# A change to a kernel

A Trainium2 kernel in Tile. Each change is traced through the code before it is run; then its result is given, and at the end why.

## The inputs

From the reference program:

~~~python
D_MODEL = 1024
BATCH = 1
SEQ = 256
DEPTH = 2
N_MIXERS = 2
SSM_EXPAND = 2
D_INNER = SSM_EXPAND * D_MODEL
HEAD_DIM = 64
N_SSM_HEADS = D_INNER // HEAD_DIM
N_GROUPS = 4
HEADS_PER_GROUP = N_SSM_HEADS // N_GROUPS
D_STATE = 128
SSM_CONV = 4
CONV_DIM = D_INNER + 2 * N_GROUPS * D_STATE
IN_PROJ_DIM = 2 * D_INNER + 2 * N_GROUPS * D_STATE + N_SSM_HEADS
CHUNK = 128
CF_KERNEL = 31
N_MEM = 256
XA_HEADS = 4
XA_HEAD_DIM = D_MODEL // XA_HEADS
D_FF = 2816
FFN_CONV = 3
EPS = 1e-6
kernel_name = "hybrid_ssd_conformer_memxattn_convffn"
_first_inputs = setup_inputs
_narrow_inputs = setup_inputs
~~~

The reference program's inputs, by name, type and shape:

~~~text
x: float32 [1, 256, 1024]
mem: float32 [1, 256, 1024]
norm_g: float32 [2, 6, 1024]
ssm_in_w: float32 [1, 1024, 5152]
ssm_conv_w: float32 [1, 4, 3072]
ssm_conv_b: float32 [1, 3072]
ssm_dt_bias: float32 [1, 32]
ssm_A_log: float32 [1, 32]
ssm_D: float32 [1, 32]
ssm_norm_g: float32 [1, 2048]
ssm_out_w: float32 [1, 2048, 1024]
cf_pw1_w: float32 [1, 1024, 2048]
cf_pw1_b: float32 [1, 2048]
cf_dw_w: float32 [1, 31, 1024]
cf_dw_b: float32 [1, 1024]
cf_ln_g: float32 [1, 1024]
cf_ln_b: float32 [1, 1024]
cf_pw2_w: float32 [1, 1024, 1024]
cf_pw2_b: float32 [1, 1024]
xa_mem_g: float32 [2, 1024]
xa_q_w: float32 [2, 1024, 1024]
xa_kv_w: float32 [2, 1024, 2048]
xa_o_w: float32 [2, 1024, 1024]
ffn_in_w: float32 [2, 1024, 5632]
ffn_conv_w: float32 [2, 3, 5632]
ffn_conv_b: float32 [2, 5632]
ffn_out_w: float32 [2, 2816, 1024]
~~~

## The kernel

This version passes the check below.

~~~python
from contextlib import ExitStack
import concourse.bass as bass
import concourse.tile as tile
from concourse import mybir
from concourse.masks import make_identity
from concourse._compat import with_exitstack
F32 = mybir.dt.float32
F32R = mybir.dt.float32r
BF16 = mybir.dt.bfloat16
AF = mybir.ActivationFunctionType
ALU = mybir.AluOpType
AX = mybir.AxisListType
PSUM = bass.MemoryType.PSUM
DRAM = bass.MemoryType.DRAM
P = 128
D = 1024
KT = D // P
T = 256
TT = T // P
DIN = 2048
NH = 32
HD = 64
G = 4
HG = 8
DS = 128
CK = 31
XH = 4
DFF = 2816
FT = DFF // P
EPS = 1e-6
U = 1024
_COLS = [
    ("sconv_w", 4 * 24), ("sconv_b", 24), ("snorm", 16), ("sD", 16),
    ("pw1_b", 16), ("dw_w", 8 * CK), ("dw_b", 8), ("ln_g", 8), ("ln_b", 8),
    ("fconv_w", 2 * 44 * 3), ("fconv_b", 2 * 44),
]
_OFF = {}
_n = 0
for _name, _w in _COLS:
    _OFF[_name] = _n
    _n += _w
NPP = _n
def _plan():
    p = [("B", i) for i in range(G)] + [("C", i) for i in range(G)]
    for i in range(16):
        p += [("xs", i), ("z", i)]
    def run(name, a, b):
        p.extend((name, i) for i in range(a, b))
    run("sout", 0, 16)
    run("k0", 0, 8)
    run("v0", 0, 8)
    run("q0", 0, 8)
    run("o0", 0, 8)
    run("k1", 0, 3)
    run("fi0", 0, 2 * FT)
    run("fo0", 0, FT)
    run("k1", 3, 6)
    run("k1", 6, 8)
    run("v1", 0, 2)
    run("pw1", 0, 2)
    run("v1", 2, 3)
    run("pw1", 2, 3)
    run("v1", 3, 4)
    run("pw1", 3, 16)
    run("v1", 4, 6)
    run("pw2", 0, 8)
    run("v1", 6, 8)
    run("q1", 0, 8)
    run("o1", 0, 8)
    run("fi1", 0, 2 * FT)
    run("fo1", 0, FT)
    return p
PLAN = _plan()
NU = len(PLAN)
NB = 6
NRAW = 4
PLAIN = ("pw1",)
AHEAD = 1
WARM0 = 24
ORDER0 = "x00 x01 g00 g01 x10 x11".split()
WARM2 = 20
NPOOL = 12
PETAPS = {7: [NPOOL] + list(range(CK - 10, CK))}
NEAR = 7
DEFER = ("a1",)
FORCE = {7: 3, 6: 4}
HOLD = 4
@with_exitstack
def trunk_kernel(ctx: ExitStack, tc: tile.TileContext, x, mem, ws, wdt, pp, hp, gains, memg, pw2b, out):
    nc = tc.nc
    cpool = ctx.enter_context(tc.tile_pool(name="cpool", bufs=1))
    stream = ctx.enter_context(tc.tile_pool(name="stream", bufs=NB))
    big = ctx.enter_context(tc.tile_pool(name="big", bufs=6))
    gpool = ctx.enter_context(tc.tile_pool(name="gpool", bufs=2))
    small = ctx.enter_context(tc.tile_pool(name="small", bufs=4))
    dram = ctx.enter_context(tc.tile_pool(name="dram", bufs=1, space=DRAM))
    ps_mm = ctx.enter_context(tc.tile_pool(name="ps_mm", bufs=4, space=PSUM))
    ps_acc = ctx.enter_context(tc.tile_pool(name="ps_acc", bufs=4, space=PSUM))
    def pmm(name):
        return ps_mm.tile([P, 512], F32, tag="mm", name=name)
    def pacc(name):
        return ps_acc.tile([P, 512], F32, tag="acc", name=name)
    def big_r(name):
        return big.tile([P, 4096], F32R, tag="big", name=name)
    def big_f(name):
        return big.tile([P, 4096], F32, tag="big", name=name)
    xt = [cpool.tile([P, D], F32, tag=f"x{t}", name=f"x{t}") for t in range(TT)]
    gq = {}
    gq["00"] = gpool.tile([P, D], F32, tag="gain", name="g_00")
    for what in ORDER0:
        h = slice(int(what[2]) * 512, int(what[2]) * 512 + 512)
        if what[0] == "g":
            nc.sync.dma_start(out=gq["00"][:, h], in_=gains[0, 0, h].partition_broadcast(P))
        else:
            t = int(what[1])
            nc.sync.dma_start(out=xt[t][:, h], in_=x[t * P : (t + 1) * P, h])
    consts = cpool.tile([P, 8], F32, tag="consts", name="consts")
    nhalf, ones = consts[:, 0:7], consts[:, 7:8]
    nc.gpsimd.memset(nhalf, -0.5)
    nc.gpsimd.memset(ones, 1.0)
    def load_gain(key, row, after=None):
        g_t = gpool.tile([P, D], F32, tag="gain", name=f"g_{key}")
        if after is not None:
            nc.gpsimd.tensor_copy(out=g_t[:, 0:1], in_=after)
        nc.sync.dma_start(out=g_t, in_=row.partition_broadcast(P))
        gq[key] = g_t
    hp_t = cpool.tile([P, 2 * NH], F32, tag="hp", name="hp_t")
    nc.sync.dma_start(out=hp_t, in_=hp.partition_broadcast(P))
    wdt_t = stream.tile([P, U], F32, tag="raw", name="wdt_t", bufs=NRAW)[:, : KT * NH].rearrange("p (k c) -> p k c", k=KT)
    nc.sync.dma_start(out=wdt_t, in_=wdt)
    ppt = cpool.tile([P, NPP], F32, tag="pp", name="ppt")
    def col(name, i):
        o = _OFF[name] + i
        return ppt[:, o : o + 1]
    ident = cpool.tile([P, P], F32, tag="ident", name="ident")
    tri = cpool.tile([P, P], F32, tag="tri", name="tri")
    with tc.high_priority():
        nc.vector.memset(tri, 1.0)
        nc.gpsimd.affine_select(out=tri, in_=tri, pattern=[[1, P]], compare_op=ALU.is_ge, fill=0.0, base=0, channel_multiplier=-1)
        make_identity(nc, ident)
    trs = cpool.tile([P, P], F32, tag="trs", name="trs")
    nc.vector.tensor_scalar(out=trs, in0=tri, scalar1=-1.0, scalar2=1.0, op0=ALU.mult, op1=ALU.add)
    junk = cpool.tile([P, D], BF16, tag="junk", name="junk")
    raws, halves = {}, {}
    state = {"raw": 0, "split": 0, "use": 0, "first": False, "behind": ()}
    def need_raw(i):
        while state["raw"] <= min(i, NU - 1):
            j = state["raw"]
            r = stream.tile([P, U], F32, tag="raw", name=f"raw{j}", bufs=NRAW)
            nc.sync.dma_start(out=r, in_=ws[j])
            raws[j] = r
            state["raw"] += 1
    need_raw(1)
    nc.sync.dma_start(out=ppt, in_=pp)
    def need_split(i, into=None):
        while state["split"] <= min(i, NU - 1):
            j = state["split"]
            need_raw(j)
            r = raws.pop(j)
            if PLAN[j][0] in PLAIN:
                halves[j] = (r,)
                state["split"] += 1
                continue
            if into is not None:
                hi, lo = into
                r = r.rearrange("p (t c) -> p t c", t=2)
            else:
                hi = stream.tile([P, U], F32R, tag="hi", name=f"hi{j}")
                lo = stream.tile([P, U], F32R, tag="lo", name=f"lo{j}")
            with ExitStack() as es:
                for ins in state["behind"]:
                    es.enter_context(tc.issue_after(ins.ins))
                state["behind"] = ()
                if state["first"]:
                    es.enter_context(tc.high_priority())
                split_to(hi, lo, r)
            halves[j] = (hi, lo)
            state["split"] += 1
    kept = {}
    def keep(name, idx, into=None):
        kept[name, idx] = take(name, idx, 0, into)
    def take(name, idx, ahead=AHEAD, into=None):
        if (name, idx) in kept:
            return kept.pop((name, idx))
        j = state["use"]
        assert PLAN[j] == (name, idx), (PLAN[j], name, idx)
        need_split(j + ahead, into)
        need_raw(j + AHEAD + NRAW)
        state["use"] += 1
        return halves.pop(j)
    def fm_plain(name, idx, act):
        ps = pmm(f"ps_{name}_{idx}")[:, :T]
        w = take(name, idx)[0].rearrange("p (k c) -> p k c", k=KT)
        for k in range(KT):
            nc.tensor.matmul(ps, lhsT=w[:, k], rhs=act[:, k], start=(k == 0), stop=(k == KT - 1))
        tick()
        return ps
    def fm_tile(hl_, act, o):
        hi, lo = (a.rearrange("p (k c) -> p k c", k=KT) for a in hl_)
        ah, al = act
        for k in range(KT):
            nc.tensor.matmul(o, lhsT=hi[:, k], rhs=al[:, k], start=(k == 0), stop=False)
            nc.tensor.matmul(o, lhsT=hi[:, k], rhs=ah[:, k], start=False, stop=False)
            state["mm"] = nc.tensor.matmul(o, lhsT=lo[:, k], rhs=ah[:, k], start=False, stop=(k == KT - 1))
    def fm(name, idx, act):
        ps = pmm(f"ps_{name}_{idx}")[:, :T]
        fm_tile(take(name, idx), act, ps)
        tick()
        return ps
    def tm_part(hl_, k, act, accs, t, first, last, hs=(0, 1)):
        hi, lo = hl_
        ah, al = act
        tok = slice(t * P, (t + 1) * P)
        sa, sl = ah(k)[:, tok], al(k)[:, tok]
        for h in hs:
            o = accs[t][h]
            cs = slice(h * 512, (h + 1) * 512)
            nc.tensor.matmul(o, lhsT=sl, rhs=hi[:, cs], start=first, stop=False)
            nc.tensor.matmul(o, lhsT=sa, rhs=lo[:, cs], start=False, stop=False)
            nc.tensor.matmul(o, lhsT=sa, rhs=hi[:, cs], start=False, stop=last)
    def tm(name, n, act, done, hold=HOLD):
        accs = [[pacc(f"a_{name}_{t}_{h}") for h in range(2)] for t in range(TT)]
        for i in range(n - hold):
            u = take(name, i)
            for t in range(TT):
                tm_part(u, i, act, accs, t, i == 0, i == n - 1)
            tick()
        tail = []
        for t in range(TT):
            if t == 0:
                for i in range(n - hold, n):
                    tail.append(take(name, i))
                    tm_part(tail[i - n + hold], i, act, accs, t, i == 0, i == n - 1)
            else:
                for h in range(2):
                    for i in range(n - hold, n):
                        tm_part(tail[i - n + hold], i, act, accs, t, i == 0, i == n - 1, (h,))
                        if i % 2:
                            tick()
            done(t, accs[t])
    clock = {"now": 0, "made": 0}
    pending = []
    def later(n, fn, *args):
        clock["made"] += 1
        pending.append((clock["now"] + n, clock["made"], fn, args))
    def tick():
        clock["now"] += 1
        run_due(clock["now"])
    def run_due(until):
        while True:
            due = sorted(((e[0], e[1], e) for e in pending if e[0] <= until), key=lambda z: z[:2])
            if not due:
                return
            e = due[0][2]
            pending.remove(e)
            e[2](*e[3])
    def rsqrt_col(o, a):
        nc.gpsimd.tensor_tensor(out=o, in0=a, in1=nhalf[:, : a.shape[-1]], op=ALU.pow)
    def split_to(hi, lo, src):
        return (
            nc.scalar.copy(out=hi, in_=src),
            nc.vector.tensor_tensor(out=lo, in0=src, in1=hi, op=ALU.subtract),
        )
    def hl_views(tile_r):
        v = tile_r.rearrange("p (s k c) -> p s k c", s=2, k=KT)
        return v[:, 0], v[:, 1]
    def warm(n, name):
        ps = pmm(f"warm_{name}")
        for _ in range(n):
            nc.tensor.transpose(out=ps[:, :P], in_=ident, identity=ident)
    def square_sum(src, name):
        ss = small.tile([P, 2], F32, tag="ss", name=f"ss_{name}")
        for h in range(2):
            nc.scalar.activation(out=junk[:, h * 512 : (h + 1) * 512], in_=src[h], func=AF.Square, scale=1.0 / 32.0, accum_out=ss[:, h : h + 1])
        return ss
    def halves_of(a):
        return a if isinstance(a, list) else [a[:, h * 512 : (h + 1) * 512] for h in range(2)]
    def mean_rsqrt(src, name, tag="rstd", bufs=4):
        ss = square_sum(halves_of(src), name)
        r = small.tile([P, 1], F32, tag=tag, name=f"r_{name}", bufs=bufs)
        nc.vector.tensor_scalar(out=r, in0=ss[:, 0:1], scalar1=ss[:, 1:2], scalar2=EPS, op0=ALU.add, op1=ALU.add)
        rsqrt_col(r, r)
        return r
    def norm(src, gain, name, xn=None):
        r = mean_rsqrt(src, name)
        if xn is None:
            xn = gpool.tile([P, D], F32, tag="xn", name=f"xn_{name}")
        for o, i, g in zip(halves_of(xn), halves_of(src), halves_of(gain)):
            state["normed"] = nc.vector.scalar_tensor_tensor(out=o, in0=i, scalar=r, in1=g, op0=ALU.mult, op1=ALU.mult)
        return xn
    def scaled(xn, src, gain, name):
        with tc.high_priority():
            for o, i, g in zip(halves_of(xn), halves_of(src), halves_of(gain)):
                nc.vector.tensor_tensor(out=o, in0=i, in1=g, op=ALU.mult)
            r = mean_rsqrt(src, name)
            dr = small.tile([P, P], F32, tag="dr", name=f"dr_{name}", bufs=2)
            state["normed"] = nc.vector.tensor_scalar(out=dr, in0=ident, scalar1=r, scalar2=None, op0=ALU.mult)
        return xn, dr
    def turn(xn, hl_, t, name):
        dr = None
        if isinstance(xn, tuple):
            xn, dr = xn
        tok = slice(t * P, (t + 1) * P)
        for h in range(2):
            pt = pmm(f"pt_{name}_{h}")
            for k in range(4):
                o, i = pt[:, k * P : (k + 1) * P], xn[:, h * 512 + k * P : h * 512 + (k + 1) * P]
                if dr is None:
                    nc.tensor.transpose(out=o, in_=i, identity=ident)
                else:
                    nc.tensor.matmul(o, lhsT=i, rhs=dr, start=True, stop=True)
            ksl = slice(4 * h, 4 * h + 4)
            if not isinstance(hl_, (tuple, list)):
                half = pt.rearrange("p (k c) -> p k c", k=4)
                last = (nc.scalar.copy(out=hl_[:, ksl, tok], in_=half),)
                continue
            last = split_to(hl_[0][:, ksl, tok], hl_[1][:, ksl, tok], pt.rearrange("p (k c) -> p k c", k=4))
        return last
    def post(t, f, gain, name, r1=None, bias=None, store=False):
        if bias is not None:
            for o, b in zip(f, halves_of(bias)):
                nc.vector.tensor_tensor(out=o, in0=o, in1=b, op=ALU.add)
        fg = gpool.tile([P, D], F32, tag="xn", name=f"fg_{name}_{t}")
        ss = square_sum(f, f"p{name}_{t}")
        times = [(o, i, g) for o, i, g in zip(halves_of(fg), f, halves_of(gain))]
        def fg_half(h):
            o, i, g = times[h]
            nc.vector.tensor_tensor(out=o, in0=i, in1=g, op=ALU.mult)
        fg_half(0)
        r = small.tile([P, 1], F32, tag="rstd", name=f"pr_{name}_{t}")
        if r1 is None:
            nc.vector.tensor_scalar(out=r, in0=ss[:, 0:1], scalar1=ss[:, 1:2], scalar2=EPS, op0=ALU.add, op1=ALU.add)
            rsqrt_col(r, r)
            fg_half(1)
        else:
            nc.vector.tensor_scalar(out=r, in0=ss[:, 0:1], scalar1=ss[:, 1:2], scalar2=r1, op0=ALU.add, op1=ALU.mult)
            nc.vector.tensor_scalar(out=r, in0=r, scalar1=r1, scalar2=EPS, op0=ALU.mult, op1=ALU.add)
            rsqrt_col(r, r)
            fg_half(1)
            nc.vector.tensor_tensor(out=r, in0=r, in1=r1, op=ALU.mult)
        for h, (o, xh) in enumerate(zip(halves_of(fg), halves_of(xt[t]))):
            nc.vector.scalar_tensor_tensor(out=xh, in0=o, scalar=r, in1=xh, op0=ALU.mult, op1=ALU.add)
            if store:
                nc.sync.dma_start(out=out[t * P : (t + 1) * P, h * 512 : (h + 1) * 512], in_=xh)
        return fg
    class Step:
        def __init__(self, name, gains_, attn=False, bare=False, **kw):
            self.name, self.gains, self.kw, self.xn, self.attn, self.r = name, gains_, kw, [], attn, []
            self.bare = bare
            self.r1 = kw.pop("r1", None)
        def done(self, t, accs):
            r1 = None if self.r1 is None else self.r1[:, t : t + 1]
            with tc.high_priority():
                xn = post(t, accs, gq[self.gains[0]], self.name, r1=r1, **self.kw)
                if self.attn:
                    for o, i, g in zip(halves_of(xn), halves_of(xt[t]), halves_of(gq[self.gains[1]])):
                        state["normed"] = nc.vector.tensor_tensor(out=o, in0=i, in1=g, op=ALU.mult)
                elif not self.bare:
                    norm(xt[t], gq[self.gains[1]], f"{self.name}_{t}", xn)
                else:
                    xn = scaled(xn, xt[t], gq[self.gains[1]], f"{self.name}_{t}")
                self.xn.append(xn)
            if self.attn:
                self.r.append(mean_rsqrt(xt[t], f"{self.name}_{t}", tag="ra", bufs=2))
        def start(self, fills, hl_):
            for f in fills[:1]:
                f()
            with tc.high_priority(), ExitStack() as es:
                if self.name in DEFER:
                    es.enter_context(tc.issue_after(state["normed"].ins))
                turn(self.xn[0], hl_, 0, f"{self.name}_0")
            for f in fills[1:]:
                f()
            with tc.high_priority():
                if self.bare:
                    warm(WARM2, self.name)
                state["behind"] = turn(self.xn[1], hl_, 1, f"{self.name}_1")
    hs = hl_views(big_r("hT_s"))
    with tc.high_priority():
        warm(WARM0, "s0")
        xns = []
        for t in range(TT):
            with ExitStack() as es:
                if t:
                    es.enter_context(tc.issue_after(state["normed"].ins))
                xns.append(scaled(gpool.tile([P, D], F32, tag="xn", name=f"xg_{t}"), xt[t], gq["00"], f"s_{t}"))
        for t in range(TT):
            last = turn(xns[t], hs, t, f"s_{t}")
    state["behind"] = last
    def cut(tile_, *widths):
        o, got = 0, []
        for w in widths:
            got.append(tile_[:, o : o + w])
            o += w
        assert o <= 4096, o
        return got
    BT, CT, Btok, dtv, csn, dta, wend, tmpa, tmpb, tmpc, cv2, *sl1 = cut(
        big_f("sc1"), G * T, G * T, G * P, 64, 64, 64, 32, 64, 64, 64, T, *[P] * 6)
    BT, CT, Btok = (a.rearrange("p (g c) -> p g c", g=G) for a in (BT, CT, Btok))
    mt0, *xs_slots = cut(big_f("sc2"), 2560, *[T] * 6)
    mt1, *sl3 = cut(big_f("sc3"), 2560, *[T] * 6)
    mt_slots = [mt0, mt1]
    xd_slots = xs_slots[4:6] + sl3[0:1]
    sz_slots, cv_slots = sl3[1:4], sl3[4:6] + [cv2]
    xw_slots, prev_slots = sl1[0:3], sl1[3:6]
    dtr, csr = xs_slots[3][: 2 * NH], xs_slots[2][:64, :P]
    dthl = stream.tile([P, U], F32R, tag="hi", name="dthl")[:, : KT * 2 * NH].rearrange("p (k c) -> p k c", k=KT)
    split_to(dthl[:, :, :NH], dthl[:, :, NH:], wdt_t)
    pdt = pmm("pdt")[:, :T]
    for k in range(KT):
        if k:
            nc.tensor.matmul(pdt[:NH], lhsT=dthl[:, k, :NH], rhs=hs[1][:, k], start=False, stop=False)
        nc.tensor.matmul(pdt[: 2 * NH], lhsT=dthl[:, k], rhs=hs[0][:, k], start=(k == 0), stop=(k == KT - 1))
        if not k:
            nc.tensor.matmul(pdt[:NH], lhsT=dthl[:, k, :NH], rhs=hs[1][:, k], start=False, stop=False)
    nc.scalar.copy(out=dtr, in_=pdt[: 2 * NH])
    aneg = hp_t[:, NH : 2 * NH]
    nc.scalar.activation(out=aneg, in_=aneg, func=AF.Exp)
    cs_d = dram.tile([64, P], F32, tag="cs_d", name="cs_d")
    def dt_turn():
        ptd = pmm("ptd")
        for c in range(2):
            nc.tensor.transpose(out=ptd[:, c * 2 * NH : (c + 1) * 2 * NH], in_=dtr[:, c * P : (c + 1) * P], identity=ident[: 2 * NH, : 2 * NH])
        two = lambda a: a.rearrange("p (c h) -> p c h", c=2)
        bias2 = hp_t[:, 0:NH].unsqueeze(1).broadcast_to([P, 2, NH])
        v = dtv
        pd = ptd[:, : 4 * NH].rearrange("p (c s h) -> p c s h", c=2, s=2)
        nc.vector.tensor_tensor(out=two(v), in0=pd[:, :, 0], in1=bias2, op=ALU.add)
        nc.vector.tensor_tensor(out=two(v), in0=two(v), in1=pd[:, :, 1], op=ALU.add)
        nc.vector.scalar_tensor_tensor(out=tmpa, in0=v, scalar=-1.0, in1=v, op0=ALU.mult, op1=ALU.min)
        nc.scalar.activation(out=tmpa, in_=tmpa, func=AF.Exp)
        nc.vector.tensor_scalar(out=tmpb, in0=tmpa, scalar1=2.0, scalar2=None, op0=ALU.add)
        nc.vector.reciprocal(out=tmpb, in_=tmpb)
        nc.vector.tensor_tensor(out=tmpa, in0=tmpa, in1=tmpb, op=ALU.mult)
        nc.vector.tensor_tensor(out=tmpb, in0=tmpa, in1=tmpa, op=ALU.mult)
        nc.vector.tensor_scalar(out=tmpc, in0=tmpb, scalar1=2.0 / 17.0, scalar2=None, op0=ALU.mult)
        for n in (15, 13, 11, 9, 7, 5, 3):
            nc.vector.scalar_tensor_tensor(out=tmpc, in0=tmpc, scalar=2.0 / n, in1=tmpb, op0=ALU.add, op1=ALU.mult)
        nc.vector.scalar_tensor_tensor(out=tmpc, in0=tmpc, scalar=2.0, in1=tmpa, op0=ALU.add, op1=ALU.mult)
        nc.vector.scalar_tensor_tensor(out=dtv, in0=v, scalar=0.0, in1=tmpc, op0=ALU.max, op1=ALU.add)
        nc.vector.scalar_tensor_tensor(out=two(dta), in0=two(dtv), scalar=-1.0, in1=aneg.unsqueeze(1).broadcast_to([P, 2, NH]), op0=ALU.mult, op1=ALU.mult)
    def dt_sums():
        pcs = pmm("pcs")
        nc.tensor.matmul(pcs[:64, 128:256], lhsT=dta, rhs=tri, start=True, stop=True)
        nc.tensor.matmul(pcs[:, 0:64], lhsT=tri, rhs=dta, start=True, stop=True)
        nc.tensor.matmul(pcs[:, 64:96], lhsT=trs, rhs=dta[:, 0:NH], start=True, stop=True)
        nc.vector.tensor_copy(out=csr, in_=pcs[:64, 128:256])
        nc.sync.dma_start(out=cs_d, in_=csr)
        nc.vector.tensor_copy(out=csn, in_=pcs[:, 0:64])
        nc.scalar.activation(out=wend, in_=pcs[:, 64:96], func=AF.Exp)
        nc.vector.tensor_tensor(out=wend, in0=wend, in1=dtv[:, 0:NH], op=ALU.mult)
    later(1, dt_turn)
    later(6, dt_sums)
    later(7, lambda: prep_load(0))
    later(9, lambda: prep(0))
    conv_n = [0]
    def conv4(ps, ct, out_ap):
        acc = cv_slots[conv_n[0] % 3]
        conv_n[0] += 1
        nc.scalar.activation(out=acc, in_=ps, func=AF.Identity, scale=col("sconv_w", 4 * ct + 3), bias=col("sconv_b", ct))
        for s in (1, 2, 3):
            nc.vector.scalar_tensor_tensor(out=acc[:, s:], in0=ps[:, : T - s], scalar=col("sconv_w", 4 * ct + 3 - s), in1=acc[:, s:], op0=ALU.mult, op1=ALU.add)
        nc.scalar.activation(out=out_ap, in_=acc, func=AF.Silu)
    grp = {}
    def prep_load(g):
        slot = mt_slots[g % 2]
        mts = []
        for c in range(2):
            mt = slot[:, c * 1024 : (c + 1) * 1024]
            nc.sync.dma_start(out=mt, in_=cs_d[c * NH + g * HG : c * NH + (g + 1) * HG, :].rearrange("h i -> (h i)").partition_broadcast(P))
            mts.append(mt.rearrange("p (h i) -> p h i", h=HG))
        E3 = slot[:, 2048:].rearrange("p (q i) -> p q i", q=4)
        src = cs_d[NH + g * HG : NH + (g + 1) * HG, :].rearrange("(q two) i -> two q i", two=2)
        for half in range(2):
            nc.sync.dma_start(out=E3[half * 64 : (half + 1) * 64], in_=src[half].partition_broadcast(64))
        grp[g] = (mts, E3)
    def prep(g):
        mts, E3 = grp[g]
        slot = mt_slots[g % 2]
        for c in range(2):
            for h in range(HG):
                j = c * NH + g * HG + h
                nc.vector.tensor_scalar(out=mts[c][:, h], in0=mts[c][:, h], scalar1=csn[:, j : j + 1], scalar2=0.0, op0=ALU.subtract, op1=ALU.min)
        nc.scalar.activation(out=slot, in_=slot, func=AF.Exp)
        pcb = pmm(f"pcb{g}")
        for c in range(2):
            cc = slice(c * P, (c + 1) * P)
            nc.tensor.matmul(pcb[:, cc], lhsT=BT[:, g, cc], rhs=CT[:, g, cc], start=True, stop=True)
        nc.tensor.transpose(out=pcb[:, T : T + P], in_=BT[:, g, :P], identity=ident)
        nc.scalar.copy(out=Btok[:, g], in_=pcb[:, T : T + P])
        cbm = small.tile([P, 2, P], F32, tag="w1", name=f"cbm{g}")
        nc.vector.tensor_tensor(out=cbm, in0=pcb[:, :T].rearrange("p (c i) -> p c i", c=2), in1=tri.unsqueeze(1).broadcast_to([P, 2, P]), op=ALU.mult)
        for c in range(2):
            nc.vector.tensor_tensor(out=mts[c], in0=mts[c], in1=cbm[:, c].unsqueeze(1).broadcast_to([P, HG, P]), op=ALU.mult)
    yg = [hl_views(big_r("yg0")), hl_views(big_r("yg1"))]
    def yh(k):
        return yg[k // 8][0][:, k % 8]
    def yl(k):
        return yg[k // 8][1][:, k % 8]
    sums = {}
    tiles = {}
    def x_turn(ft):
        xs, xd, xw = xs_slots[ft % 4], xd_slots[ft % 3], xw_slots[ft % 3]
        pt = (pmm if ft == 15 else pacc)(f"ptx{ft}")
        for c in range(2):
            nc.tensor.transpose(out=pt[:, c * P : (c + 1) * P], in_=xs[:, c * P : (c + 1) * P], identity=ident)
        he = lambda a: a.rearrange("p (h e) -> p h e", h=2)
        che = lambda a: a.rearrange("p (c h e) -> p c h e", c=2, h=2)
        dt2 = dtv.rearrange("p (c h) -> p c h", c=2)[:, :, 2 * ft : 2 * ft + 2]
        nc.vector.tensor_tensor(out=che(xd[:, :T]), in0=che(pt[:, :T]), in1=dt2.unsqueeze(3).broadcast_to([P, 2, 2, HD]), op=ALU.mult)
        for h in range(2):
            hc_ = slice(h * HD, (h + 1) * HD)
            nc.scalar.activation(out=xw[:, hc_], in_=pt[:, hc_], func=AF.Copy, scale=wend[:, 2 * ft + h : 2 * ft + h + 1])
        tiles[ft] = pt
    def y_diag(ft):
        g, q = ft // 4, ft % 4
        xd, pt = xd_slots[ft % 3], tiles[ft]
        mts = grp[g][0]
        nc.tensor.matmul(pt[:, T : T + P], lhsT=Btok[:, g], rhs=xw_slots[ft % 3], start=True, stop=True)
        py = (pmm if ft >= 14 else pacc)(f"py{ft}")
        for hf in range(2):
            for c in range(2):
                nc.tensor.matmul(
                    py[hf * HD : (hf + 1) * HD, c * P : (c + 1) * P], lhsT=xd[:, c * P + hf * HD : c * P + (hf + 1) * HD],
                    rhs=mts[c][:, 2 * q + hf], start=True, stop=True)
        nc.scalar.copy(out=prev_slots[ft % 3], in_=pt[:, T : T + P])
        tiles[ft] = py
    def y_off(ft):
        g, q = ft // 4, ft % 4
        py, E3 = tiles.pop(ft), grp[g][1]
        nc.tensor.matmul(py[:, T : T + P], lhsT=prev_slots[ft % 3], rhs=CT[:, g, P:], start=True, stop=True)
        yt = small.tile([P, T], F32, tag="w1", name=f"yt{ft}")
        y2 = small.tile([P, P], F32, tag="w1", name=f"y2{ft}")
        nc.vector.scalar_tensor_tensor(out=yt, in0=xs_slots[ft % 4], scalar=col("sD", ft), in1=py[:, :T], op0=ALU.mult, op1=ALU.add)
        nc.vector.tensor_tensor(out=y2, in0=py[:, T : T + P], in1=E3[:, q], op=ALU.mult)
        nc.vector.tensor_tensor(out=yt[:, P:], in0=yt[:, P:], in1=y2, op=ALU.add)
        nc.vector.tensor_tensor(out=yt, in0=yt, in1=sz_slots[ft % 3], op=ALU.mult)
        sq = small.tile([P, T], F32, tag="w1" if ft else "mean", name=f"sq{ft}", bufs=None if ft else 1)
        nc.scalar.activation(out=sq, in_=yt, func=AF.Square)
        nc.scalar.activation(out=yh(ft), in_=yt, func=AF.Copy, scale=col("snorm", ft))
        nc.vector.scalar_tensor_tensor(out=yl(ft), in0=yt, scalar=col("snorm", ft), in1=yh(ft), op0=ALU.mult, op1=ALU.subtract)
        if ft == 0:
            sums["sq"] = sq
        else:
            nc.gpsimd.tensor_tensor(out=sums["sq"], in0=sums["sq"], in1=sq, op=ALU.add)
    for nm, dst, c0 in (("B", BT, 16), ("C", CT, 20)):
        for i in range(G):
            conv4(fm(nm, i, hs), c0 + i, dst[:, i])
    for ft in range(16):
        if ft % 4 == 0 and ft < 12:
            later(4, prep_load, ft // 4 + 1)
            later(6, prep, ft // 4 + 1)
        conv4(fm("xs", ft, hs), ft, xs_slots[ft % 4])
        later(1, x_turn, ft)
        later(3, y_diag, ft)
        later(4, y_off, ft)
        nc.scalar.activation(out=sz_slots[ft % 3], in_=fm("z", ft, hs), func=AF.Silu)
    load_gain("01", gains[0, 1], after=csn[:, 0:1])
    load_gain("02", gains[0, 2], after=csn[:, 0:1])
    r1 = small.tile([P, TT], F32, tag="r1", name="r1", bufs=1)
    def r1_done():
        psq = pmm("psq")
        for t in range(TT):
            nc.tensor.matmul(psq[:, t : t + 1], lhsT=sums["sq"][:, t * P : (t + 1) * P], rhs=ones, start=True, stop=True)
        nc.vector.tensor_scalar(out=r1, in0=psq[:, :TT], scalar1=1.0 / DIN, scalar2=EPS, op0=ALU.mult, op1=ALU.add)
        rsqrt_col(r1, r1)
    later(6, r1_done)
    def load_mem(l, mv, after):
        gm = gpool.tile([P, D], F32, tag="mem", name=f"gm{l}", bufs=1)
        nc.gpsimd.tensor_copy(out=gm[:, 0:1], in_=after)
        nc.sync.dma_start(out=gm, in_=memg[l].partition_broadcast(P))
        for t in range(TT):
            m = gpool.tile([P, D], F32, tag="xn", name=f"mem{l}_{t}")
            nc.gpsimd.tensor_copy(out=m[:, 0:1], in_=after)
            nc.sync.dma_start(out=m, in_=mem[t * P : (t + 1) * P, :])
            later(2 + 2 * t, lambda t_, m_: later(2, turn, norm(m_, gm, f"m{l}_{t_}", m_), mv, t_, f"m{l}_{t_}"), t, m)
    def k_unit(l, i, mv, kv):
        split_to(kv[0][:, i], kv[1][:, i], fm(f"k{l}", i, mv))
    def v_views(v):
        v4 = v.rearrange("p (s t c) -> p s t c", s=2, t=TT)
        return v4[:, 0], v4[:, 1]
    def v_chunk(l, i, mv, vv, between=None):
        ps = pmm(f"ps_v{l}_{i}")
        us = [take(f"v{l}", 2 * i + c) for c in range(2)]
        def rows(a, k):
            if len(a.shape) == 3:
                return a[:, k // 2, k % 2 * T : (k % 2 + 1) * T]
            return a[:, k * T : (k + 1) * T]
        for t in range(TT):
            tok = slice(t * P, (t + 1) * P)
            o = ps[:, t * T : (t + 1) * T]
            for k in range(KT):
                hi, lo = (rows(a, k % 4) for a in us[k // 4])
                nc.tensor.matmul(o, lhsT=mv[1][:, k, tok], rhs=hi, start=(k == 0), stop=False)
                nc.tensor.matmul(o, lhsT=mv[0][:, k, tok], rhs=lo, start=False, stop=False)
                nc.tensor.matmul(o, lhsT=mv[0][:, k, tok], rhs=hi, start=False, stop=(k == KT - 1))
            tick()
            if t == 0 and between is not None:
                between()
        cs = slice(i * T, (i + 1) * T)
        split_to(vv[0][:, :, cs], vv[1][:, :, cs], ps.rearrange("p (t c) -> p t c", t=TT))
    mv0 = hl_views(big_r("memT0"))
    later(7, load_mem, 0, mv0, r1[:, 0:1])
    st_s = Step("s", ("01", "02"), attn=True, r1=r1)
    tm("sout", 16, (yh, yl), st_s.done)
    def attention(l, ha, rs, kv, vv, done, mid=None):
        qT = hl_views(big_r(f"qT{l}"))
        pvs = {}
        st = small.tile([P, XH, TT, 2], F32, tag="st", name=f"st{l}", bufs=1)
        rq = small.tile([P, 2, TT], F32, tag="rq", name=f"rq{l}", bufs=1)
        for t in range(TT):
            for s, f in ((0, 1.0 / 16.0), (1, -1.0 / 16.0)):
                nc.vector.tensor_scalar(out=rq[:, s, t : t + 1], in0=rs[t], scalar1=f, scalar2=None, op0=ALU.mult)
        late = {}
        def scores(h):
            ps = pmm(f"psc{l}_{h}")
            pv = pvs[h] = small.tile([P, TT, T], F32, tag="w2", name=f"pv{l}_{h}", bufs=3)
            for t in range(TT):
                o = ps[:, t * T : (t + 1) * T]
                tok = slice(t * P, (t + 1) * P)
                for k in range(2):
                    d = 2 * h + k
                    nc.tensor.matmul(o, lhsT=qT[1][:, d, tok], rhs=kv[0][:, d], start=(k == 0), stop=False)
                    nc.tensor.matmul(o, lhsT=qT[0][:, d, tok], rhs=kv[1][:, d], start=False, stop=False)
                    nc.tensor.matmul(o, lhsT=qT[0][:, d, tok], rhs=kv[0][:, d], start=False, stop=(k == 1))
            mx = st[:, h, :, 0]
            nc.vector.tensor_reduce(out=mx, in_=ps.rearrange("p (t c) -> p t c", t=TT), axis=AX.X, op=ALU.max)
            nc.vector.tensor_tensor(out=mx, in0=mx, in1=rq[:, 1], op=ALU.mult)
            for t in range(TT):
                nc.scalar.activation(out=pv[:, t], in_=ps[:, t * T : (t + 1) * T], func=AF.Exp, scale=rq[:, 0, t : t + 1], bias=st[:, h, t, 0:1], accum_out=st[:, h, t, 1:2])
            nc.vector.reciprocal(out=st[:, h, :, 1], in_=st[:, h, :, 1])
            for t in range(TT):
                nc.vector.tensor_scalar(out=pv[:, t], in0=pv[:, t], scalar1=st[:, h, t, 1:2], scalar2=None, op0=ALU.mult)
        def p_turn(h):
            if h == 0:
                late["p"] = big_r(f"ptr{l}").rearrange("p (h s m c) -> p h s m c", h=XH, s=2, m=2)
            ptv = late["p"]
            pt = pmm(f"ptp{l}_{h}")
            for m in range(2):
                for t in range(TT):
                    nc.tensor.transpose(out=pt[:, m * T + t * P : m * T + (t + 1) * P], in_=pvs[h][:, t, m * P : (m + 1) * P], identity=ident)
            split_to(ptv[:, h, 0], ptv[:, h, 1], pt.rearrange("p (m c) -> p m c", m=2))
        def values(h):
            if h == 0:
                late["o"] = hl_views(big_r(f"oT{l}"))
            oT, ptv = late["o"], late["p"]
            po = pmm(f"po{l}_{h}")
            for c in range(2):
                o = po[:, c * T : (c + 1) * T]
                cs = slice(h * T + c * P, h * T + (c + 1) * P)
                for m in range(2):
                    nc.tensor.matmul(o, lhsT=vv[0][:, m, cs], rhs=ptv[:, h, 1, m], start=(m == 0), stop=False)
                    nc.tensor.matmul(o, lhsT=vv[1][:, m, cs], rhs=ptv[:, h, 0, m], start=False, stop=False)
                    nc.tensor.matmul(o, lhsT=vv[0][:, m, cs], rhs=ptv[:, h, 0, m], start=False, stop=(m == 1))
            sl = slice(2 * h, 2 * h + 2)
            split_to(oT[0][:, sl], oT[1][:, sl], po.rearrange("p (k c) -> p k c", k=2))
        for i in range(KT):
            ps = fm(f"q{l}", i, ha)
            split_to(qT[0][:, i], qT[1][:, i], ps)
            if i % 2:
                later(1, scores, i // 2)
                later(3, p_turn, i // 2)
                later(4, values, i // 2)
        run_due(clock["now"])
        if mid is not None:
            mid()
        tm(f"o{l}", KT, (lambda k: late["o"][0][:, k], lambda k: late["o"][1][:, k]), done)
    def ffn(l, hf, done):
        hid = [hl_views(big_r(f"hid{l}_{i}")) for i in range(3)]
        for i in range(FT):
            acc = small.tile([P, 2, T], F32, tag="w2", name=f"facc{l}_{i}", bufs=3)
            for c in range(2):
                ct = l * 44 + c * FT + i
                u = fm(f"fi{l}", 2 * i + c, hf)
                nc.scalar.activation(out=acc[:, c], in_=u, func=AF.Identity, scale=col("fconv_w", 3 * ct + 2), bias=col("fconv_b", ct))
                for s in (1, 2):
                    nc.vector.scalar_tensor_tensor(out=acc[:, c, s:], in0=u[:, : T - s], scalar=col("fconv_w", 3 * ct + 2 - s), in1=acc[:, c, s:], op0=ALU.mult, op1=ALU.add)
            nc.scalar.activation(out=acc[:, 0], in_=acc[:, 0], func=AF.Silu)
            nc.vector.tensor_tensor(out=acc[:, 1], in0=acc[:, 0], in1=acc[:, 1], op=ALU.mult)
            split_to(hid[i // 8][0][:, i % 8], hid[i // 8][1][:, i % 8], acc[:, 1])
        tm(f"fo{l}", FT, (lambda k: hid[k // 8][0][:, k % 8], lambda k: hid[k // 8][1][:, k % 8]), done)
    ha0 = hl_views(big_r("hT_a0"))
    kv0 = hl_views(big_r("k0"))
    vv0 = v_views(big_r("v0"))
    st_s.start([lambda: [k_unit(0, i, mv0, kv0) for i in range(2)], lambda: [k_unit(0, i, mv0, kv0) for i in range(2, 8)], lambda: [v_chunk(0, i, mv0, vv0) for i in range(4)]], ha0)
    def gains_for(*keys):
        for k in keys:
            load_gain(k, gains[int(k[0]), int(k[1])])
    later(3, gains_for, "03", "04")
    st_a0 = Step("a0", ("03", "04"))
    mv1 = []
    def mem1():
        mv1.extend(hl_views(big_r("memT1")))
        load_mem(1, mv1, gq["04"][:, 0:1])
    attention(0, ha0, st_s.r, kv0, vv0, st_a0.done, mid=mem1)
    hf0 = hl_views(big_r("hT_f0"))
    kv1 = hl_views(big_r("k1"))
    st_a0.start([lambda: k_unit(1, 0, mv1, kv1), lambda: [k_unit(1, i, mv1, kv1) for i in (1, 2)]], hf0)
    st_f0 = Step("f0", ("05", "10"))
    later(4, gains_for, "05", "10")
    ffn(0, hf0, st_f0.done)
    hc_ = big_f("hT_c")
    hc = hc_[:, : KT * T].rearrange("p (k c) -> p k c", k=KT)
    qones = hc_[:, KT * T : KT * T + P]
    nc.gpsimd.memset(qones, 2.0 / D)
    st_f0.start([lambda: k_unit(1, 3, mv1, kv1), lambda: [k_unit(1, i, mv1, kv1) for i in (4, 5)]], hc)
    cc_ = big_f("cc")
    cin = [cc_[:, i * T : (i + 1) * T] for i in range(7)] + [hc_[:, 4096 - T :]]
    W = T + 1
    cw = cc_[:, 7 * T :]
    nc.gpsimd.memset(cw[:, : 8 * W].rearrange("p (k c) -> p k c", k=8)[:, :, 0:1], 1.0)
    nc.gpsimd.memset(cw[:, 8 * W : 8 * W + 1], 1.0)
    cout = [cw[:, i * W + 1 : (i + 1) * W] for i in range(8)]
    pbuf = big_f("pbuf").rearrange("p (k c) -> p k c", c=T)
    made = {"p": 0}
    def tap(i, s):
        return col("dw_w", i * CK + CK - 1 - s)
    def conv(i):
        on_pe = PETAPS.get(i, ())
        if on_pe:
            acc = [pacc(f"cacc{i}{c}")[:, :T] for c in range(2)]
        else:
            both = pacc(f"cacc{i}")
            acc = [both[:, c * T : (c + 1) * T] for c in range(2)]
        with tc.issue_after(state["mm"].ins):
            for n, s in enumerate(on_pe):
                nc.tensor.matmul(acc[0][:, s:], lhsT=diag[i, s], rhs=cin[i][:, : T - s], start=(n == 0), stop=(n == len(on_pe) - 1))
        with tc.high_priority():
            for c in range(2):
                s = NPOOL + c
                if s not in on_pe:
                    nc.scalar.activation(out=acc[c][:, s:], in_=cin[i][:, : T - s], func=AF.Copy, scale=tap(i, s))
        for s in range(NPOOL + 2, CK):
            if s in on_pe:
                continue
            o = acc[(s - NPOOL) % 2][:, s:]
            nc.vector.scalar_tensor_tensor(out=o, in0=cin[i][:, : T - s], scalar=tap(i, s), in1=o, op0=ALU.mult, op1=ALU.add)
        nc.scalar.activation(out=cout[i], in_=cin[i], func=AF.Identity, scale=tap(i, 0), bias=col("dw_b", i))
        return i, acc, [cout[i]]
    def conv_pool(i, acc, sums, a, b):
        for s in range(a, b):
            q = pbuf[:, made["p"] % 16]
            made["p"] += 1
            nc.scalar.activation(out=q[:, s:], in_=cin[i][:, : T - s], func=AF.Copy, scale=tap(i, s))
            if s == 1:
                sums.append(q)
            else:
                o = sums[s % 2][:, s:]
                nc.gpsimd.tensor_tensor(out=o, in0=o, in1=q[:, s:], op=ALU.add)
        if b == NPOOL:
            nc.gpsimd.tensor_tensor(out=cout[i][:, 1:], in0=cout[i][:, 1:], in1=sums[1][:, 1:], op=ALU.add)
    def conv_sum(i, acc, _):
        for c in range(2):
            o = cout[i][:, NPOOL + c :]
            nc.vector.tensor_tensor(out=o, in0=o, in1=acc[c][:, NPOOL + c :], op=ALU.add)
    for k in (("k1", 6), ("k1", 7), ("v1", 0)):
        keep(*k)
    v1_ = big_r("v1")
    vv1 = v_views(v1_)
    v14 = v1_.rearrange("p (s t c) -> p s t c", s=2, t=TT)
    keep("v1", 1)
    early = {
        1: (2, (v14[:, 0, :, 512:], v14[:, 1, :, 512:])),
        2: (3, [gpool.tile([P, D], F32R, tag="xn", name=f"v1_3{c}").rearrange("p (t c) -> p t c", t=2) for c in "hl"]),
    }
    later(6, gains_for, "11", "12")
    diag = {}
    for i, taps in PETAPS.items():
        for s in taps:
            diag[i, s] = hc_[:, KT * T + (1 + len(diag)) * P :][:, :P]
            nc.scalar.activation(out=diag[i, s], in_=ident, func=AF.Copy, scale=tap(i, s))
    assert len(diag) < 14
    state["first"] = True
    parts = []
    for i in range(8):
        pp_ = []
        for c in range(2):
            pp_.append(fm_plain("pw1", 2 * i + c, hc))
            if 2 * i + c in early:
                keep("v1", *early[2 * i + c])
        pa, pg = pp_
        sg = small.tile([P, T], F32, tag="w1", name=f"sg{i}")
        with tc.high_priority():
            si = nc.scalar.activation(out=sg, in_=pg, func=AF.Sigmoid, bias=col("pw1_b", 8 + i))
            nc.vector.scalar_tensor_tensor(out=cin[i], in0=pa, scalar=col("pw1_b", i), in1=sg, op0=ALU.add, op1=ALU.mult)
        if i == 7:
            k_unit(1, 6, mv1, kv1)
        if i in FORCE:
            with tc.issue_after(si.ins):
                conv_pool(*parts[i - 1], FORCE[i], NPOOL)
        parts.append(conv(i))
        conv_pool(*parts[i], 1, FORCE.get(i + 1, NPOOL))
        if i:
            conv_sum(*parts[i - 1])
        if i == NEAR:
            near = pmm("near")[:, :T]
            for j in range(4):
                nc.tensor.matmul(near, lhsT=qones, rhs=cout[j], start=(j == 0), stop=(j == 3))
    conv_sum(*parts[7])
    def centre(tiles):
        for i in tiles:
            nc.vector.tensor_tensor(out=cout[i], in0=cout[i], in1=near, op=ALU.subtract)
    centre(range(8))
    k_unit(1, 7, mv1, kv1)
    pgram = [pacc(f"pgram{t}")[:, : P + 1] for t in range(TT)]
    def sums(tiles):
        for i in tiles:
            for t in range(TT):
                o = i * W + t * (P + 1)
                nc.tensor.matmul(pgram[t], lhsT=cout[i][:, t * P : (t + 1) * P], rhs=cw[:, o : o + P + 1], start=(i == 0), stop=(i == 7))
    sums(range(5))
    v_chunk(1, 0, mv1, vv1)
    sums(range(5, 8))
    nc.scalar.activation(out=junk[:, 0:1], in_=cout[7][:, 0:1], func=AF.Silu)
    lr = small.tile([P, 3, TT], F32, tag="lr", name="lr", bufs=1)
    rs = lr[:, 2]
    pmr = [pacc(n) for n in ("pm", "pr")]
    def spread(p, col_):
        for t in range(TT):
            nc.tensor.matmul(p[:, t * P : (t + 1) * P], lhsT=col_[:, t : t + 1].broadcast_to([P, P]), rhs=ident, start=True, stop=True)
    with tc.high_priority():
        for t in range(TT):
            nc.vector.tensor_scalar(out=lr[:, 1, t : t + 1], in0=pgram[t][:, t * P : t * P + 1], scalar1=1.0 / D, scalar2=None, op0=ALU.mult)
        spread(pmr[0], lr[:, 1])
        for t in range(TT):
            dj = small.tile([P, P], F32, tag="w1", name=f"dj{t}")
            nc.vector.scalar_tensor_tensor(out=dj, in0=pgram[t][:, 1 - t : 1 - t + P], scalar=1.0 / D, in1=ident, op0=ALU.mult, op1=ALU.mult, accum_out=lr[:, 0, t : t + 1])
        nc.vector.tensor_tensor(out=rs, in0=lr[:, 1], in1=lr[:, 1], op=ALU.mult)
        nc.vector.scalar_tensor_tensor(out=rs, in0=lr[:, 0], scalar=EPS, in1=rs, op0=ALU.add, op1=ALU.subtract)
        rsqrt_col(rs, rs)
        for i in range(8):
            nc.vector.tensor_tensor(out=cout[i], in0=cout[i], in1=pmr[0][:, :T], op=ALU.subtract)
    state["first"] = False
    v_chunk(1, 1, mv1, vv1, lambda: spread(pmr[1], rs))
    v_chunk(1, 2, mv1, vv1)
    yc = hl_views(big_r("yc"))
    for i in range(8):
        nc.vector.tensor_tensor(out=cout[i], in0=cout[i], in1=pmr[1][:, :T], op=ALU.mult)
        nc.scalar.activation(out=cout[i], in_=cout[i], func=AF.Silu, scale=col("ln_g", i), bias=col("ln_b", i))
        split_to(yc[0][:, i], yc[1][:, i], cout[i])
    b2 = gpool.tile([P, D], F32, tag="mem", name="b2", bufs=1)
    nc.sync.dma_start(out=b2, in_=pw2b.partition_broadcast(P))
    st_c = Step("c", ("11", "12"), attn=True, bias=b2)
    tm("pw2", KT, (lambda k: yc[0][:, k], lambda k: yc[1][:, k]), st_c.done)
    ha1 = hl_views(big_r("hT_a1"))
    st_c.start([lambda: None, lambda: v_chunk(1, 3, mv1, vv1)], ha1)
    later(3, gains_for, "13", "14")
    st_a1 = Step("a1", ("13", "14"), bare=True)
    attention(1, ha1, st_c.r, kv1, vv1, st_a1.done)
    hf1 = hl_views(big_r("hT_f1"))
    st_a1.start([], hf1)
    later(4, gains_for, "15")
    def done_f1(t, accs):
        post(t, accs, gq["15"], "f1", store=True)
    ffn(1, hf1, done_f1)
    assert not pending, pending
def _layout(i):
    import numpy as np
    A = {k: np.asarray(v) for k, v in i.items()}
    win = A["ssm_in_w"][0]
    XB, BB, CB, DT = DIN, 2 * DIN, 2 * DIN + G * DS, 2 * DIN + 2 * G * DS
    fm_src = {
        "z": win[:, :DIN], "xs": win[:, XB:BB], "B": win[:, BB:CB], "C": win[:, CB:DT],
        "k0": A["xa_kv_w"][0][:, :D], "k1": A["xa_kv_w"][1][:, :D],
        "v0": A["xa_kv_w"][0][:, D:], "v1": A["xa_kv_w"][1][:, D:],
        "q0": A["xa_q_w"][0], "q1": A["xa_q_w"][1],
    }
    pair_src = {"pw1": A["cf_pw1_w"][0], "fi0": A["ffn_in_w"][0], "fi1": A["ffn_in_w"][1]}
    tm_src = {
        "sout": A["ssm_out_w"][0], "o0": A["xa_o_w"][0], "o1": A["xa_o_w"][1], "pw2": A["cf_pw2_w"][0],
        "fo0": A["ffn_out_w"][0], "fo1": A["ffn_out_w"][1],
    }
    ws = np.empty((NU, P, U), np.float32)
    for j, (name, n) in enumerate(PLAN):
        if name[0] == "v":
            c = fm_src[name].reshape(2, 4, P, -1)[n % 2, :, :, n // 2 * 256 : (n // 2 + 1) * 256]
            ws[j] = c.transpose(1, 0, 2).reshape(P, U)
        elif name in fm_src:
            c = fm_src[name].reshape(KT, P, -1)[..., n * P : (n + 1) * P]
            ws[j] = c.transpose(1, 0, 2).reshape(P, U)
        elif name in pair_src:
            c = pair_src[name].reshape(KT, P, 2, -1)[:, :, n % 2, n // 2 * P : (n // 2 + 1) * P]
            ws[j] = c.transpose(1, 0, 2).reshape(P, U)
        else:
            ws[j] = tm_src[name].reshape(-1, P, D)[n]
    wdt = np.ascontiguousarray(win[:, DT:].reshape(KT, P, NH).transpose(1, 0, 2))
    def ch(a):
        a = a.reshape(a.shape[:-1] + (-1, P))
        return np.moveaxis(a, -1, 0)
    pp = np.empty((P, NPP), np.float32)
    def put(name, a):
        w = dict(_COLS)[name]
        pp[:, _OFF[name] : _OFF[name] + w] = a.reshape(P, w)
    put("sconv_w", ch(A["ssm_conv_w"][0]).transpose(0, 2, 1))
    put("sconv_b", ch(A["ssm_conv_b"][0]))
    put("snorm", ch(A["ssm_norm_g"][0]))
    put("sD", ch(np.repeat(A["ssm_D"][0], HD)))
    put("pw1_b", ch(A["cf_pw1_b"][0]))
    put("dw_w", ch(A["cf_dw_w"][0]).transpose(0, 2, 1))
    put("dw_b", ch(A["cf_dw_b"][0]))
    put("ln_g", ch(A["cf_ln_g"][0]))
    put("ln_b", ch(A["cf_ln_b"][0]))
    put("fconv_w", ch(A["ffn_conv_w"]).transpose(0, 1, 3, 2))
    put("fconv_b", ch(A["ffn_conv_b"]))
    hp = np.concatenate([A["ssm_dt_bias"][0], A["ssm_A_log"][0]])
    return {
        "x": A["x"][0], "mem": A["mem"][0], "ws": ws, "wdt": wdt, "pp": pp, "hp": hp,
        "gains": A["norm_g"], "memg": A["xa_mem_g"], "pw2b": A["cf_pw2_b"][0],
    }
_INS = ["x", "mem", "ws", "wdt", "pp", "hp", "gains", "memg", "pw2b"]
_OUTS = [((T, D), "float32")]
def kernel(**inputs):
    import numpy as _np
    import concourse.bacc as _bacc
    import concourse.tile as _tile
    from concourse import mybir as _mybir
    from concourse.bass_utils import run_bass_kernel_spmd as _run
    laid = _layout(inputs)
    nc = _bacc.Bacc("TRN2", target_bir_lowering=False, num_devices=1)
    arrays, args = {}, []
    for name in _INS:
        a = _np.ascontiguousarray(laid[name])
        arrays[f"in_{name}_dram"] = a
        args.append(nc.dram_tensor(f"in_{name}_dram", a.shape, _mybir.dt.from_np(a.dtype), kind="ExternalInput").ap())
    for i, (shape, dtype) in enumerate(_OUTS):
        dt = _mybir.dt.from_np(_np.dtype(dtype))
        args.append(nc.dram_tensor(f"out_{i}_dram", shape, dt, kind="ExternalOutput").ap())
    with _tile.TileContext(nc) as tc:
        trunk_kernel(tc, *args)
    r = _run(nc, [arrays], core_ids=[0])
    got = tuple(r.results[0][f"out_{i}_dram"] for i in range(len(_OUTS)))
    return got[0].reshape(1, T, D)
~~~

## The check

Each version is built for the chip and then run in the instruction-level simulator with its race detector on. The run must end, and the outputs must be finite and agree with the reference within bounds. A version can fail by a data race, a semaphore race, a deadlock, NaN or inf, wrong values, a read of memory that it has not written, or a refusal by the build. The simulator fills memory that was never written with NaN and refuses most reads of bytes that still belong to an earlier tile. Tile gives a tile its slot at its first write; tiles of one tag take their slots in the order in which the code first writes them, while other ready work may be reordered; a deadlock over slots is found when the kernel is built. The race detector takes semaphore waits and drains, with what follows from them, as order. Queue order serves between TensorE's matmuls and transposes, except in the row-tile case below; on another engine it does not order a compute instruction's write after an earlier compute instruction's read, whatever the distance. It also counts as data races, when nothing orders them, two engines on one PSUM bank and 32-partition quadrant, reads included; two matmuls from different row tiles of one tiling mode into one bank and quadrant; and two Pool instructions in which different Q7 cores both read or both write the same 16 partitions, the cores being counted from each operand's start partition. A wait on an engine's compute instruction covers its earlier compute instructions. Most reads of SBUF or PSUM bytes last written under another tensor's name are refused, padding included.

## Change 1, to the kernel above

~~~diff
--- before.py
+++ after.py
@@ -478,9 +478,8 @@
         mts, E3 = grp[g]
         slot = mt_slots[g % 2]
         for c in range(2):
-            for h in range(HG):
-                j = c * NH + g * HG + h
-                nc.vector.tensor_scalar(out=mts[c][:, h], in0=mts[c][:, h], scalar1=csn[:, j : j + 1], scalar2=0.0, op0=ALU.subtract, op1=ALU.min)
+            j = c * NH + g * HG
+            nc.vector.tensor_tensor(out=mts[c], in0=mts[c], in1=csn[:, j : j + HG].unsqueeze(2).broadcast_to([P, HG, P]), op=ALU.subtract)
         nc.scalar.activation(out=slot, in_=slot, func=AF.Exp)
         pcb = pmm(f"pcb{g}")
         for c in range(2):
@@ -491,7 +490,7 @@
         cbm = small.tile([P, 2, P], F32, tag="w1", name=f"cbm{g}")
         nc.vector.tensor_tensor(out=cbm, in0=pcb[:, :T].rearrange("p (c i) -> p c i", c=2), in1=tri.unsqueeze(1).broadcast_to([P, 2, P]), op=ALU.mult)
         for c in range(2):
-            nc.vector.tensor_tensor(out=mts[c], in0=mts[c], in1=cbm[:, c].unsqueeze(1).broadcast_to([P, HG, P]), op=ALU.mult)
+            nc.vector.scalar_tensor_tensor(out=mts[c], in0=mts[c], scalar=1.0, in1=cbm[:, c].unsqueeze(1).broadcast_to([P, HG, P]), op0=ALU.min, op1=ALU.mult)
     yg = [hl_views(big_r("yg0")), hl_views(big_r("yg1"))]
     def yh(k):
         return yg[k // 8][0][:, k % 8]
@@ -529,7 +528,7 @@
         g, q = ft // 4, ft % 4
         py, E3 = tiles.pop(ft), grp[g][1]
         nc.tensor.matmul(py[:, T : T + P], lhsT=prev_slots[ft % 3], rhs=CT[:, g, P:], start=True, stop=True)
-        yt = small.tile([P, T], F32, tag="w1", name=f"yt{ft}")
+        yt = py[:, :T]
         y2 = small.tile([P, P], F32, tag="w1", name=f"y2{ft}")
         nc.vector.scalar_tensor_tensor(out=yt, in0=xs_slots[ft % 4], scalar=col("sD", ft), in1=py[:, :T], op0=ALU.mult, op1=ALU.add)
         nc.vector.tensor_tensor(out=y2, in0=py[:, T : T + P], in1=E3[:, q], op=ALU.mult)
~~~

### Trace

1. Hunks in order.
   - Hunk 1, `prep`: sixteen `tensor_scalar` calls (subtract, then min with 0) become two `tensor_tensor` subtracts over `mts[c]` [128, 8, 128], with `csn` columns j..j+7 broadcast on the last axis.
   - Hunk 2, `prep`: the product with `cbm` becomes `scalar_tensor_tensor` with `min 1.0`, then `mult`.
   - Hunk 3, `y_off`: `yt` moves from a tag "w1" SBUF tile to `py[:, :T]`, the first 1 KiB of a PSUM bank.

2. Indices of hunk 1. For g=0, c=0, j=0 and the slice is 0:8. For g=2, c=1, j=32+16=48 and the slice is 48:56. For g=3, c=1, j=56 and the slice is 56:64, the end of the 64-wide `csn`. Old column `c*NH + g*HG + h` equals new j+h. `unsqueeze(2)` gives [128, 8, 1], which broadcasts to [128, 8, 128] and matches `mts[c]`. Both inputs are fp32 in SBUF starting at partition 0, so the quadrant hazard for two SBUF inputs does not arise.

3. Who writes the bytes? `nc.vector.tensor_copy(out=csn, ...)` in `dt_sums` is due at tick 6, and `prep(0)` at tick 9. `prep_load` fills all of `slot`: two 1024-wide parts plus E3's 512, which is 2560. Tile tracks the DMA, the subtract and the exp on these views, so the larger instructions have the same dependencies as the old ones.

4. Does moving the min change the values? Partition j, column i holds cs_i - cs_j. `dta` is never positive, so cs falls along the chunk. For i >= j the difference is at most 0 up to rounding, and exp gives at most about 1. Clamping before exp at 0 or after it at 1 agrees. For i < j the difference is positive and `tri` makes `cbm` zero. A finite exp is cut to 1.0 and multiplied by 0.

5. Can exp overflow for i < j? The exponent is a sum of dt·exp(A_log) over up to 127 tokens. Beyond about 88.7 fp32 overflows. With exp(A_log) of 14 and dt of 0.1 the sum is about 178, so +inf in `slot` is plausible, but the printed inputs do not give A_log or dt_bias. The inf then meets `op0=ALU.min` with 1.0 before the multiply: min(inf, 1) = 1, and 1·0 = 0. No inf·0 is formed, and `y_diag` reads `mts` only after that write. E3 is disjoint and not shifted, so it holds exp of nonpositive sums. An infinity may therefore exist between the exp and the min. The check as stated requires finite outputs; whether an intermediate inf also stops the run is not decided by the printed lines. This stays as a risk.

6. Hunk 2 operands: `in0` and `out` are the same SBUF view, `in1` is SBUF `cbm` with a broadcast, and all are fp32. In-place access is element for element. `cbm` is written just before.

7. Hunk 3 operands, one VectorE instruction at a time, since a second PSUM tensor input would read as zeros.
   - The first has `xs_slots` (SBUF) and `py[:, :T]` (PSUM), with out on the same PSUM bytes in fp32: one PSUM input.
   - `y2` reads `py[:, T:T+P]` and SBUF E3.
   - The add takes PSUM `yt[:, P:]` and SBUF `y2`.
   - The next takes PSUM `yt` and SBUF `sz_slots`.
   - `yl` takes PSUM `yt` and SBUF `yh`.
   - ScalarE reads PSUM for `sq` and `yh`, which is legal. GpSimd adds only `sq` into `sums["sq"]`, both SBUF.

8. Does the y_off matmul disturb `yt`? `start=True` into columns 256:384 clears has_written bits, not data, and columns 0:256 are complete by then. No later matmul accumulates into this `py`. VectorE writes come after it by tracked bank order.

9. Do the engines collide on the bank? ScalarE now reads `py` for `sq` and `yh` between VectorE accesses. The accesses are within one tensor, where Tile serializes any same-bank pair of two engines. `yl` also needs `yh`. The next tenant waits for the release, which depends on all accessors.

10. Does the longer life of `py` lock the slots? `py0` to `py13` use tag "acc", and `py14` and `py15` use "mm", four slots each. Formerly the last `py` reader was `y2`; now it is `yl`, in the same `y_off` call. No PSUM tile is first written between those two. `yl` waits on `y2`, `sz_slots`, the `sq` slots and `yg`, none of which needs a newer PSUM slot. For "sout", the four accumulators wait for older `py` and `ptx` releases that depend on earlier instructions. Tag "w1" loses one tile per trip, and its width is still set by `sq` (1 KiB).

11. Forecast. The index, operand and slot checks close. The riskiest new access is the unclamped exp, whose possible infinity is removed by `op0=ALU.min` with `scalar=1.0` before the zero mask. The remaining fault would be E, if the simulator refuses an infinite intermediate. A pass is somewhat likelier.

Verdict before the run: it passes the check (chance of passing: 57 in 100).

### Result

The version produced NaN or inf.

~~~text
NonfiniteError: dt.float32@sc2_188_set:[[4096, 128], [1, 2560]]_acted has 1087 nonfinite elements, 0.33172607421875%
~~~

## Trying a fix

Step 5 of the trace found this: `sc2` holds `mt0`, and the pattern [1, 2560] is the whole `slot` of the unclamped Exp. The message's 1087 elements are 0.3317% of 128·2560. The repair must bound the differences before Exp; `op0=ALU.min` with 1.0 comes too late. One clamp over both chunks also covers `mt1`.

~~~diff
--- before.py
+++ after.py
@@ -481,4 +481,5 @@
             j = c * NH + g * HG
             nc.vector.tensor_tensor(out=mts[c], in0=mts[c], in1=csn[:, j : j + HG].unsqueeze(2).broadcast_to([P, HG, P]), op=ALU.subtract)
+        nc.vector.tensor_scalar(out=slot[:, :2048], in0=slot[:, :2048], scalar1=0.0, scalar2=None, op0=ALU.min)
         nc.scalar.activation(out=slot, in_=slot, func=AF.Exp)
         pcb = pmm(f"pcb{g}")
~~~

Columns 0 to 2047 are exactly the two `mts` views, so Exp now sees the same nonpositive values there as in the passing kernel and returns at most about 1. The 512 columns of E3 were never clamped and stay as they were. The later `min` with 1.0 becomes harmless. No tile is added, and Tile orders the in-place clamp between subtract and Exp. The remaining risk is a fault of `yt` in PSUM that the early stop hid, though its bank and slot order recount cleanly. Chance of passing: 88 in 100.

The patched version passed the check.

The pass confirms that the clamp before Exp removes the nonfinite result, and shows no second fault behind it; the patched version was not run on a chip. It cures the fault. It gives up moving the min out of the pre-Exp work: one clamp joins the two subtracts, and the later `op0=ALU.min` with `scalar=1.0` is now redundant. The hunk `yt = py[:, :T]` passed only together with the rest.

## Why change 1 failed

The rule comes from the check, which lists NaN or inf without limiting it to the outputs, and from the message, which names the output of Exp: an activation's own result has to be finite, whatever a later instruction does to it. Before the change, `scalar2=0.0` with `op1=ALU.min` kept every exponent in `mts` at or below 0, the entries that `tri` masks included.

On a chip, not run, min(inf, 1) = 1 by ordinary arithmetic, and `tri` zeroes that entry in `cbm`, so harm is unlikely.

The trace in hindsight. Step 5 reached the cause and left it open as a risk. It called +inf in `slot` plausible, and wrote that "whether an intermediate inf also stops the run is not decided by the printed lines". The check's unlimited "NaN or inf" already pointed to yes, and the message shows that an intermediate stops the run. Step 11 named the same risk and still held a pass somewhat likelier; the later `op0=ALU.min` that it cited leaves the infinity in the output of Exp.

The values of A_log and dt_bias are not printed, so before the run the overflow was plausible rather than proved. But removing the old min left no upper bound on the exponents at all.

Step 4's equivalence holds for the final product, not for the intermediate. The third hunk of the change, `yt = py[:, :T]`, stands in the patched version and passed in the simulator, which agrees with steps 7 to 10 there.

To carry over. When a clamp moves from before an exponential to after it, bound the exponent over every element computed, masked ones included. If it exceeds about 88.7 in fp32 on the inputs that are run, this checker rejects the exponential's output even where a later min and mask would remove it.
